# A change to a kernel

A Trainium2 kernel in raw Bass. Each change is traced through the code before it is run; then its result is given, and at the end why.

## The inputs

From the reference program:

~~~python
D_MODEL = 1024
BATCH = 1
SEQ = 512
DEPTH = 2
GRID_W = 64
CTX_LEN = 256
N_AB = (DEPTH + 1) // 2
N_C = DEPTH // 2
A_HEADS = 8
A_KV_HEADS = 2
A_HEAD_DIM = 64
A_WIDTH = A_HEADS * A_HEAD_DIM
A_KV_WIDTH = A_KV_HEADS * A_HEAD_DIM
WINDOW = 128
Q_BLOCK = WINDOW
ROPE_BASE = 10000.0
B_WIDTH = D_MODEL // 2
CONV_W = 3
AB_IN_WIDTH = 2 * A_WIDTH + 2 * A_KV_WIDTH + 4 * B_WIDTH
AB_OUT_WIDTH = A_WIDTH + B_WIDTH
C_HEADS = 8
C_KEY_DIM = 128
C_VAL_DIM = D_MODEL // C_HEADS
C_F_WIDTH = C_HEADS * C_KEY_DIM
C_I_WIDTH = C_HEADS * C_VAL_DIM
C_IN_WIDTH = 3 * C_F_WIDTH + 2 * C_I_WIDTH
CHUNK = 32
DEEPNORM_ALPHA = (2 * DEPTH) ** 0.25
DEEPNORM_BETA = (8 * DEPTH) ** -0.25
LN_EPS = 1e-5
RMS_EPS = 1e-6
N_EVEN = (DEPTH + 1) // 2
N_ODD = DEPTH // 2
HEAD_DIM = 64
ATT_HEADS = D_MODEL // (2 * HEAD_DIM)
ATT_WIDTH = ATT_HEADS * HEAD_DIM
ROPE_DIM = HEAD_DIM // 4
ROPE_THETA = 500000.0
DILATED_BRANCHES = ((128, 1), (512, 4), (2048, 16))
ATT_BLOCK = 128
NEG_INF = -1e30
def setup_inputs(seed=0):
    out = dict(first_inputs(seed))
    for name, value in second_inputs(seed + 1).items():
        if name != "x":
            out[name + "_2"] = value
    return out
def setup_inputs(seed=0):
    import zlib
    import numpy as np
    out = dict(_drawn_inputs(seed))
    spreads = {}
    factors = {'ctx': 3.771,
     'sink_ab': 64.0,
     'gnorm_c': 6.724,
     's5_a_re_2': 200.0,
     'rg_conv_b_2': 3.287,
     'rg_b_r_2': 62.602,
     'rg_b_i_2': 26.327,
     's5_a_im_2': 30.32,
     's5_log_dt_2': 36.08,
     's5_b_re_2': 42.248,
     's5_b_im_2': 40.176,
     's5_c_re_2': 41.632,
     's5_c_im_2': 40.872}
    for name, (base, spread) in spreads.items():
        noise = np.random.default_rng([zlib.crc32(name.encode()), seed]).standard_normal(out[name].shape)
        drawn = base * np.exp(spread * noise) if base else spread * noise
        out[name] = __import__('jax').numpy.asarray(drawn.astype(out[name].dtype))
    for name, factor in factors.items():
        out[name] = (out[name] * factor).astype(out[name].dtype)
    return out
~~~

## The kernel

This version passes the check below. Parts that the changes do not touch are left out, as marked.

~~~python
from contextlib import ExitStack
import numpy as np
import concourse.bass as bass
from concourse import mybir
F32 = mybir.dt.float32
U32 = mybir.dt.uint32
I32 = mybir.dt.int32
ALU = mybir.AluOpType
ACT = mybir.ActivationFunctionType
AX = mybir.AxisListType
P = 128
D = 1024
KD = D // P
L = 512
LC = 256
TL = L // P
TC = LC // P
LT = L + LC
HEADS = 8
DH = 64
AW = HEADS * DH
# ... lines 22 to 27 left out
WC = 256
WSLOTS = 3
HH = 2
# ... lines 31 to 33 left out
def table_layout():
# ... lines 35 to 37 left out
    at, out = 0, {}
# ... lines 39 to 100 left out
def program(nc, a, out, stop=99):
    lay, tw = table_layout()
    ctx = ExitStack()
    with ctx:
        sems = {}
        def sem(name):
            if name not in sems:
                sems[name] = ctx.enter_context(nc.semaphore(name))
            return sems[name]
# ... lines 110 to 116 left out
        def view(at, *dims, name="part"):
            made_views[0] += 1
            t = nc.alloc_sbuf_tensor_at(f"{name}{made_views[0]}", [P, *dims], F32, offset=base + 4 * at)
            return t[(slice(None),) * (1 + len(dims))]
# ... lines 121 to 124 left out
        IDENT, ONES = tab("ident"), tab("ones")
        VEC = view(take_words(256), 256, name="vectors")
        MOD = view(take_words(96), 2, 24, 2, name="mods")
# ... lines 128 to 131 left out
        GT = view(gt_at, 2, D, name="gate_rows")
# ... lines 133 to 135 left out
        HT = view(ht_at, KD, LT, name="acts")
# ... lines 137 to 143 left out
        filled = sem("psum_filled")
        emptied = {"v": sem("dve_emptied"), "a": sem("act_emptied")}
        units, order, by_engine = {}, [], {"v": 0, "a": 0}
# ... lines 147 to 150 left out
        released = []
        w = work
        AQ = view(w, 4, LT, name="a_q")
        AKV = view(w + 3072, 2, LT, name="a_kv")
        AY = view(w + 4608, KD, LT, name="a_y")
        AGA, AGB = AY[:, 0:4, :], AY[:, 4:8, :]
        AU = view(w + 10752, 4, LT + 4, name="a_u")
# ... lines 158 to 168 stand in the diff
        SC = view(w + 20752, KD, 32, name="silu_cond")
        PICK = tab("pick")
        assert w + 21008 <= 53100
        hg = [[view(w + 6144 * b + 1536 * k, HH, LT, name=("h_z", "h_t", "h_k", "h_p")[k]) for b in range(2)] for k in range(4)]
# ... lines 173 to 176 left out
        HSC = [view(at, TL * HH, P, name="h_scores") for at in (bc_at, w + 19456)]
# ... lines 178 to 184 left out
        assert w + 20480 <= 53100, free
        STEPS = [(hb, d) for hb in range(HEADS // HH) for d in range(2)]
        LAST = len(STEPS) - 1
        G_UNITS = [("g", c, part) for c in range(4) for part in range(2)]
        products = {}
        def c_slots(st):
            hb, d = STEPS[st]
            units = [("z", st + 1, part) for part in range(3)] if st + 1 < len(STEPS) else []
            if hb + 1 < HEADS // HH:
# ... lines 194 to 202 stand in the diff
        EU = view(w + 6144, 4, L, name="e_u")
        EPB = view(w + 8192, 2, L, name="e_probs")
        EPT = view(w + 9216, 2, L, name="e_probs_t")
        EOT = view(w + 10240, 2, AW, name="e_o")
# ... lines 207 to 301 left out
        def read_of(label):
            _, e, k = units[label]
            return emptied[e], k
        def product_filled(unit):
            return sem("products_filled"), products[unit] + 1
        def product_emptied(unit):
            return sem("products_emptied"), products[unit] + 1
        def product_bank(unit):
            return obank[products[unit] % 2]
        def fill_of(label):
            return filled, units[label][0] + 1
        def bank(label):
            return ring[units[label][0] % 3]
# ... lines 315 to 340 left out
        def cols(wap, c0, n=WC, k0=0, kt=KD):
            return [(0, n, wap[k0 * P:(k0 + kt) * P, c0:c0 + n].rearrange("(k p) n -> p k n", p=P))]
        AB_GATES = (("ga", 768), ("gb", 2816))
        AB_BETWEEN = (("bg", 1792), ("xb", 1280), ("cg", 2304))
# ... lines 345 to 369 stand in the diff
        for u, unit in enumerate(a_woven):
            place = min(A_PLACES - 1, A_PLACES * (2 * sum(a_costs[:u]) + a_costs[u]) // (2 * sum(a_costs)))
            AB_FILL.setdefault(2 * place, []).append(unit)
        mod_no = {}
        def att_blocks(kind, qt):
            if kind == "A":
                b = [(L, TL, None), (L + P, TL + 1, None)]
                if qt < TL:
                    if qt > 0:
                        b.append(((qt - 1) * P, qt - 1, tab("win_lo")))
                    b.append((qt * P, qt, None))
# ... lines 381 to 418 left out
        def _(pe):
            def take(label, engine):
                n = len(order)
                if n >= 3:
                    e, k = units[order[n - 3]][1:]
                    pe.wait_ge(emptied[e], k)
                by_engine[engine] += 1
                units[label] = (n, engine, by_engine[engine])
                order.append(label)
                return ring[n % 3]
            def chunk(pieces, kt=KD):
                n = len(chunks)
                s = n % WSLOTS
                chunks.append((pieces, kt))
                wcount[s] += 16 * len(pieces)
                pe.wait_ge(wload[s], wcount[s])
                return WR[:, s]
# ... lines 436 to 440 left out
            def gemm_f(name, wt, c0, n, ctx_on, eng, lat_on=True, pieces=None, lhs=None, rhs=HT):
                wv = chunk(pieces or cols(wt, c0, n))
# ... lines 443 to 543 left out
            def gemm_t(name, wt, c0, tiles, eng, act=HT, kts=(KD,)):
                groups = [g for g in (range(0, 4), range(4, 6)) if g.start < tiles]
                if len(kts) > 1:
                    ps = take(name + ".t0", eng)
                    k0 = 0
                    for ci, kt in enumerate(kts):
                        wv = chunk(cols(wt, c0, WC, k0, kt), kt)
# ... lines 551 to 562 left out
                wv = chunk(cols(wt, c0))
# ... lines 564 to 578 left out
            def mod_rows(l, j):
                mod_no[l, j] = len(chunks)
                wv = chunk(cols(a["w_ada"][l], j * WC))
                ps = take(f"mr{l}.{j}", "a")
                for k in range(KD):
                    q = 32 * (k % 4)
                    last = pe.matmul(ps[q:q + 32, 0:WC], SC[:, k, :], wv[:, k, :], start=k < 4, stop=k >= 4)
                last.then_inc(filled, 1)
                used_with_unit()
            def mod_turn(l, j):
                pe.wait_ge(*read_of(f"mr{l}.{j}"))
                ps = take(f"mod{l}.{j}", "a")
                for m in range(2):
                    last = pe.matmul(ps[:, 2 * m:2 * m + 2], MR[:, j % 2, m * P:(m + 1) * P], PICK, start=True, stop=True)
                last.then_inc(filled, 1)
            def mod_run(l, j0, j1):
                for j in range(j0, j1):
                    mod_rows(l, j)
# ... lines 597 to 610 stand in the diff
                    qt, place = divmod(i, HEADS)
                    h = HEAD[kind][place]
# ... lines 613 to 615 left out
                    elif what == "scores" and i % 2 == 0:
                        blocks = att_blocks(kind, qt)
                        both = [(take(f"{kind}s{i + x}", "a"), HEAD[kind][place + x]) for x in range(2)]
                        for b, (c0, _, mask) in enumerate(blocks):
# ... lines 620 to 650 left out
            pe.transpose(ps[:, 512:512 + 68], VR[0:68, 1, :], IDENT[0:68, 0:68]).then_inc(filled, 1)
# ... lines 652 to 654 left out
            mod_run(0, 0, 8)
            wab = a["w_in_ab"][0]
            def head_columns(at, c):
                return [(m * P + g * DH, DH, wab[:, at + (4 * g + 2 * c + m) * DH:at + (4 * g + 2 * c + m + 1) * DH]
                         .rearrange("(k p) n -> p k n", p=P)) for m in range(2) for g in range(2)]
            def head_rows(c):
                wt = a["w_out_ab"][0][:, c * WC:(c + 1) * WC]
                return [("rows", (64 * g, 64 * g + 64, 0, 4), wt[256 * g:256 * g + 256, :].rearrange("(k p) n -> p k n", p=DH)) for g in range(2)] + \
                    [("rows", (0, P, 4, KD), wt[AW:D, :].rearrange("(k p) n -> p k n", p=P))]
            for c in range(2):
# ... lines 665 to 673 stand in the diff
                ps = take(f"rope{c}", "v")
                for j, (src, i) in enumerate(tl):
                    last = pe.matmul(ps[:, j * L:(j + 1) * L], tab("rot_ax"), src[:, i, 0:L], start=True, stop=True)
# ... lines 677 to 689 stand in the diff
            def y_product(o, t, hi, lo):
                ts = slice(t * P, (t + 1) * P)
# ... lines 692 to 696 left out
            def y_unit(c, t):
                if t == 0:
                    parts_of["y", c] = split_chunk(f"y0.{c}", head_rows(c))
                ps = take(f"y0.{c}.{t}", "v")
                if c == 0:
                    pe.wait_ge(sem("y_lo"), t + 1)
                y_product(ps[:, 0:WC], t, *parts_of["y", c]).then_inc(filled, 1)
                if t == TL - 1:
# ... lines 705 to 717 stand in the diff
                    return
                nm, c, x, m = unit
                if x == 0 and m == 0:
                    parts_of[nm, c] = split_chunk(f"{nm}{c}", cols(wab, dict(AB_BETWEEN)[nm] + c * WC))
                hi, lo = parts_of[nm, c]
                t0, n = ((0, L), (L, LC))[x]
                ps = take(f"{nm}{c}.{x}{m}", "v")
# ... lines 725 to 744 left out
                last.then_inc(filled, 1)
                used_with_unit()
# ... lines 747 to 753 stand in the diff
            pe.wait_ge(*read_of("h1.3"))
            wc = a["w_in_c"][0]
            C_COLS = {"z": lambda key: 1024 * (1 + key % 2) + (key // 2) * WC, "q": lambda key: key * WC,
                      "i": lambda key: 3072 + key * WC, "g": lambda key: 4096 + key * WC}
# ... lines 758 to 786 stand in the diff
            def levels(st, i):
                d = STEPS[st][1]
                pe.wait_ge(sem("hg_w"), 7 * st + i + 1)
                ps = take(f"lv{st}.{i}", "v")
                W = HW[(7 * st + i) % 2]
# ... lines 792 to 806 left out
            def s5_rows():
# ... lines 808 to 810 left out
                pe.transpose(ps[:, 0:64], SROW[0:64, :], IDENT[0:64, 0:64]).then_inc(filled, 1)
            def turn_heads(hb, ps):
                pe.wait_ge(sem("c_y"), hb + 1)
                for j in range(HH):
                    for t in range(TL):
                        h = HH * hb + j
# ... lines 817 to 841 stand in the diff
                    for j, ch in enumerate(chs):
                        for h in range(HH):
                            o = (HH * j + h) * P
                            last = pe.transpose(ps[:, o:o + P], HZ[b][:, h, ch * P:(ch + 1) * P], IDENT)
# ... lines 846 to 851 left out
                for part, chs in enumerate((seq[0:4], seq[4:5])):
                    pe.wait_ge(*read_of(f"kt{st}.{part}"))
# ... lines 854 to 941 left out
            for c in range(2):
                wv = chunk(cols(we, 3 * AW + c * WC))
# ... lines 944 to 1097 left out
            for nm, wt in (("r", a["rg_w_r_2"][0]), ("i", a["rg_w_i_2"][0])):
                wv = chunk([(0, WC, wt.rearrange("h (k p) j -> p (h k) j", p=P))])
# ... lines 1100 to 1115 left out
        def _(sp):
# ... lines 1117 to 1122 left out
            for n, (pieces, kt) in enumerate(chunks):
                if n == 10:
                    sp.dma_start(TAB[:, TAB_FIRST:tw], a["tables"][:, TAB_FIRST:tw]).then_inc(sem("tables_in"), 16)
                if n >= WSLOTS:
                    sp.wait_ge(*released[n - WSLOTS])
# ... lines 1128 to 1135 left out
        def _(act):
# ... lines 1137 to 1143 left out
            def hi_upto(name):
                while made["a"] <= split_no[name]:
                    i = made["a"]
                    made["a"] += 1
                    slot, kt, w_hi, loaded, count_, by, done, _ = splits[i]
                    if by == "v":
                        continue
                    act.wait_ge(loaded, count_)
                    if i >= 2 and i != split_no["em1.0"]:
                        act.wait_ge(*released[split_chunks[i - 2]])
                    act.activation(w_hi[:, 0:kt, :], WR[:, slot, 0:kt, :], ACT.Copy).then_inc(done, 1)
# ... lines 1155 to 1164 left out
            for t in range(6):
                act.wait_ge(*fill_of(f"h0.{t}"))
                act.activation(HT[:, :, t * P:(t + 1) * P], bank(f"h0.{t}")[:, :].rearrange("p (k c) -> p k c", k=KD),
                               ACT.Copy).then_inc(emptied["a"], 1)
            def mod_row_copy(l, j):
                act.wait_ge(*fill_of(f"mr{l}.{j}"))
                if j >= 2:
                    act.wait_ge(*fill_of(f"mod{l}.{j - 2}"))
                act.activation(MR[:, j % 2, :], bank(f"mr{l}.{j}")[:, 0:WC], ACT.Copy).then_inc(emptied["a"], 1)
            def mod_columns(l, j):
                act.wait_ge(*fill_of(f"mod{l}.{j}"))
                for m in range(2):
                    g = 24 * l + 2 * j + m
                    ins = act.activation(MOD[:, l, 2 * j + m, :], bank(f"mod{l}.{j}")[:, 2 * m:2 * m + 2], ACT.Identity,
                                         bias=VEC[:, V_BADA + g:V_BADA + g + 1])
                ins.then_inc(emptied["a"], 1)
            def mod_run(l, j0, j1):
                for j in range(j0, j1):
                    mod_row_copy(l, j)
# ... lines 1184 to 1194 stand in the diff
            act.wait_ge(*fill_of("h0.5"))
            for i in range(2 * KD):
                t0, t1 = ((0, L), (L, LT))[i // KD]
                act.wait_ge(sem("h0_made"), i + 1)
                act.activation(H_HI[:, i % KD, t0:t1], HT[:, i % KD, t0:t1], ACT.Copy).then_inc(sem("h_hi"), 1)
            hi_upto("q1")
# ... lines 1201 to 1227 stand in the diff
                    qt, place = divmod(i, HEADS)
                    h = HEAD[kind][place]
# ... lines 1230 to 1232 left out
                    elif what == "scores":
# ... lines 1234 to 1249 left out
                    elif what == "turn" and i % 2 == 0:
# ... lines 1251 to 1255 left out
                        act.activation(PT[:, i % 2, 0:nb * P], ps[:, 0:nb * P], ACT.Copy).then_inc(emptied["a"], 1)
            def y_hi(qt):
                ts = slice(qt * P, (qt + 1) * P)
# ... lines 1259 to 1285 stand in the diff
            for unit in Y_AFTER:
                woven(unit)
# ... lines 1288 to 1290 left out
            def h1_tile(t):
                act.wait_ge(*fill_of(f"h1.{t}"))
                j = 0 if t < TL else 1
                for k in range(KD):
                    ins = act.activation(HT[:, k, t * P:(t + 1) * P], bank(f"h1.{t}")[:, k * P:(k + 1) * P], ACT.Identity,
                                         bias=MOD[:, 1, k, j:j + 1], scale=MOD[:, 1, 8 + k, j:j + 1])
                ins.then_inc(emptied["a"], 1)
            hi_upto("yc0.2")
            ln_root(1, 0, 4)
# ... lines 1300 to 1306 stand in the diff
            act.dma_start(GN, a["gnorm_c"][0].rearrange("(p o) -> p o", o=1)).then_inc(sem("gn_in"), 16)
            def take_product(unit):
                kind, k, part = unit
                act.wait_ge(*product_filled(unit))
                ps = product_bank(unit)
                two = ps[:, :].rearrange("p (t c) -> p t c", t=2)
                if kind == "z" and part < 2:
                    ins = act.activation(HZ[k % 2][:, part, 0:L], ps[:, 0:L], ACT.Copy)
                elif kind == "z":
                    ins = act.activation(HZ[k % 2][:, :, L:LT], two, ACT.Copy)
                elif kind == "q":
                    ins = act.activation(HQ[k % 2][:, part, :], ps[:, 0:L], ACT.Silu)
                elif kind == "i":
                    ins = act.activation(HI[k % 2][:, 2 * part:2 * part + 2, :], two, ACT.Copy)
                else:
                    if unit == G_UNITS[0]:
                        act.wait_ge(sem("hg_w"), 7 * (LAST - 1))
                    ins = act.activation(CG[k][:, 2 * part:2 * part + 2, :], two, ACT.Silu)
                ins.then_inc(sem("products_emptied"), 1)
            DEC = [SM[:, 128 + 12 * b:140 + 12 * b] for b in range(2)]
            def log1p_exp(st):
# ... lines 1328 to 1330 left out
                act.activation(t[:, :, :], t[:, :, :], ACT.Ln, bias=ONES[:, 0:1]).then_inc(sem("hg_ln"), 1)
# ... lines 1332 to 1360 left out
            def s5_row_loads():
                act.wait_ge(*read_of(f"lv{LAST - 1}.6"))
# ... lines 1363 to 1367 left out
            def heads_hi(hb):
                act.wait_ge(*fill_of(f"cy{hb}"))
# ... lines 1370 to 1397 stand in the diff
                    act.wait_ge(*fill_of(f"kt{st}.{part}"))
                    act.activation(HKT[part][:, :, :], bank(f"kt{st}.{part}")[:, 0:n * P].rearrange("p (h c) -> p h c", h=n),
                                   ACT.Copy).then_inc(emptied["a"], 1)
                level_exp(7 * st + 2)
                between(0)
                if st == LAST:
# ... lines 1404 to 1425 left out
            act.wait_ge(*fill_of(f"oi{LAST}"))
# ... lines 1427 to 1433 left out
            for k, nm in enumerate(("re", "im")):
                act.dma_start(SCRAW[k], a[f"s5_c_{nm}_2"][0].rearrange("(i g) c p -> (g c) i p", i=4)).then_inc(sem("s5_c_in"), 16)
                act.dma_start(SBRAW[k], a[f"s5_b_{nm}_2"][0].rearrange("(j g) p c -> (g p) j c", g=2)).then_inc(sem("s5_b_in"), 16)
# ... lines 1437 to 1478 left out
            def s5_weights(k):
                act.wait_ge(*fill_of(f"sw{k}1"))
                act.activation(SWT[k][:, 8:16, :], bank(f"sw{k}1")[:, :].rearrange("p (j c) -> p j c", j=8),
                               ACT.Copy).then_inc(emptied["a"], 1)
# ... lines 1483 to 1487 left out
            for c in range(2):
                act.wait_ge(*fill_of(f"eu{c}"))
                act.activation(U_TOK[:, 8 * c:8 * c + 8, :, :].rearrange("p j s c -> p s j c"),
                               bank(f"eu{c}")[:, :].rearrange("p (s j c) -> p s j c", s=CH, j=8), ACT.Copy).then_inc(emptied["a"], 1)
            for k in range(2):
                s5_weights(k)
            for k in range(2):
                act.activation(SBR4[k][:, :, :, :], SBB[k].unsqueeze(2).to_broadcast([P, PAIRS, CH, SC_]),
                               ACT.Copy).then_inc(sem("s5_rep"), 1)
# ... lines 1497 to 1504 left out
            def e_woven(unit):
                if unit[0] == "ev":
                    _, c, t = unit
                    act.wait_ge(*fill_of(f"ev{c}.{t}"))
                    act.activation(EV[:, t, c * WC:(c + 1) * WC], bank(f"ev{c}.{t}")[:, 0:WC], ACT.Copy).then_inc(emptied["a"], 1)
# ... lines 1510 to 1519 left out
            def y_hi_e(t):
# ... lines 1521 to 1524 left out
                act.activation(E_HI[:, :, ts], EY[:, :, ts], ACT.Copy).then_inc(sem("ey_hi"), 1)
# ... lines 1526 to 1542 left out
            def x_hi_parts(index):
                for t in range(TL):
                    ts = slice(t * P, (t + 1) * P)
                    act.wait_ge(*read_of(f"n{index + 2}.{t}"))
                    act.activation(X_HI[:, :, ts], NT[:, :, ts], ACT.Copy).then_inc(sem("x_hi"), 1)
            def ffn(l, n):
                x_hi_parts(2 * l)
                for step, (what, half, c) in enumerate(ffn_steps()):
                    if what == "pair":
# ... lines 1552 to 1558 left out
                        act.activation(F_HI[c - HALVES[half][0]][:, :, :], FSG[:, q % 2], ACT.Copy).then_inc(sem("f_hi"), 1)
                    else:
                        if half == 0:
                            for g in range(2):
                                act.wait_ge(*fill_of(f"fm{l}0{c}.{g}"))
                                act.activation(FX[:, 2 * g:2 * g + 2, c * 512:(c + 1) * 512],
                                               bank(f"fm{l}0{c}.{g}")[:, :].rearrange("p (t c) -> p t c", t=2), ACT.Copy).then_inc(emptied["a"], 1)
# ... lines 1566 to 1580 left out
            act.activation(SM[:, 216:224], SM[:, 216:224], ACT.Ln, bias=ONES[:, 0:1]).then_inc(sem("lam_ln"), 1)
            def gate(nm, h, dst, func, scale, bias):
                act.wait_ge(*fill_of(f"rg{nm}{h}"))
# ... lines 1584 to 1606 left out
            def out_hi(t):
                act.wait_ge(sem("rg_out"), t + 1)
                act.activation(R_HI[:, t, :], RM[:, t, :], ACT.Copy).then_inc(sem("rg_out_hi"), 1)
# ... lines 1610 to 1619 left out
            hi_upto("om1.0")
            for t in range(TL):
                out_squares(2, "om", 0, t, RJ)
            hi_upto("om1.1")
# ... lines 1624 to 1627 left out
        @block.vector
# ... lines 1629 to 1641 stand in the diff
                    ps = bank(f"{name}{t}")
                    j = 0 if t < TL else 1
                    for k in range(KD):
                        ins = dve.tensor_scalar(HT[:, k, t * P:(t + 1) * P], ps[:, k * P:(k + 1) * P], MOD[:, l, 8 + k, j:j + 1],
                                                MOD[:, l, k, j:j + 1], ALU.mult, ALU.add)
                    ins.then_inc(emptied["v"], 1)
            def join_part(label, c, t0, nt, tmp):
                dve.wait_ge(*fill_of(label))
                gate = GT[:, 0 if t0 < TL else 1, c * WC:(c + 1) * WC].unsqueeze(1).to_broadcast([P, nt, WC])
                xs = X[:, t0:t0 + nt, c * WC:(c + 1) * WC]
                ins = dve.tensor_tensor(tmp[:, 0:nt, :], bank(label)[:, 0:nt * WC].rearrange("p (t c) -> p t c", t=nt), gate, ALU.mult)
# ... lines 1653 to 1690 left out
            dve.wait_ge(*read_of("mod0.7"))
            for j, label, t0, t1 in ((0, "h0.3", 0, L), (1, "h0.5", L, LT)):
                dve.wait_ge(*read_of(label))
# ... lines 1694 to 1701 stand in the diff
            lat_u = lambda c: AU[:, 2 * c:2 * c + 2, 1:1 + L]
            ctx_u = lambda c: AU[:, 2 * c:2 * c + 2, L + 3:L + 3 + LC]
            def two(ps, n):
                return ps[:, 0:2 * n].rearrange("p (m t) -> p m t", m=2)
            cosb = lambda n: tab("cos_ax").unsqueeze(1).to_broadcast([P, n, L])
            sinb = lambda n: tab("sin_ax").unsqueeze(1).to_broadcast([P, n, L])
# ... lines 1708 to 1719 left out
            def conv_part(i, x):
                s0, n, d0 = ((0, L, 0), (L + 2, LC, L))[x]
                acc = ACV[:, i % 2, d0:d0 + n]
                wcol = lambda j: VEC[:, V_CONV + 4 * j + i:V_CONV + 4 * j + i + 1]
                link(dve.tensor_scalar(acc, AU[:, i, s0:s0 + n], wcol(0), None, ALU.mult))
                for j in (1, 2):
# ... lines 1726 to 1734 stand in the diff
                        dve.wait_ge(sem(f"x_again{c}"), 16)
                    join_part(f"y0.{c}.{t}", c, t, 1, ATMP)
                    return
                nm, c, x, m = unit
                i = 2 * c + m
                t0, n = ((0, L), (L, LC))[x]
                label = f"{nm}{c}.{x}{m}"
                if nm == "bg" and c == 0 and x == 0 and m == 0:
# ... lines 1743 to 1745 left out
                if nm == "bg":
                    ins = dve.tensor_tensor(AGB[:, i, t0:t0 + n], AGB[:, i, t0:t0 + n], ps, ALU.mult)
                else:
                    u = AU[:, i, 1:1 + L] if x == 0 else AU[:, i, L + 3:L + 3 + LC]
                    ins = dve.tensor_copy(u, ps) if nm == "xb" else dve.tensor_tensor(u, u, ps, ALU.mult)
# ... lines 1751 to 1757 stand in the diff
            def add_window(qt, scores):
                if qt >= TL:
# ... lines 1760 to 1764 left out
                elif qt == 0:
# ... lines 1766 to 1825 left out
            dve.wait_ge(sem("ctx_again"), 16)
# ... lines 1827 to 1834 stand in the diff
            QS = 128.0 ** -0.5
# ... lines 1836 to 1851 left out
                        dve.tensor_tensor_scan(HP[b][:, h, 0:L], tab("chunk"), HT_[b][:, h, 0:L], 0.0, ALU.mult, ALU.add)
                        last = dve.tensor_tensor_scan(HP[b][:, h, L:LT], tab("chunk", 0, LC), HT_[b][:, h, L:LT], 0.0, ALU.mult, ALU.add)
# ... lines 1854 to 1860 left out
                        dve.tensor_tensor_scan(HP[b][:, h, 1:L], HT_[b][:, h, 0:L - 1], tab("chunk", 1, L), 0.0, ALU.add, ALU.mult)
                        last = dve.tensor_tensor_scan(HP[b][:, h, L + 1:LT], HT_[b][:, h, L:LT - 1], tab("chunk", 1, LC), 0.0, ALU.add, ALU.mult)
# ... lines 1863 to 1968 left out
                dve.wait_ge(*read_of(f"cy{hb}"))
# ... lines 1970 to 1975 stand in the diff
                dve.wait_ge(*product_emptied(("q", hb, 1)))
# ... lines 1977 to 1998 left out
                else:
                    dve.wait_ge(sem("s5_dt_in"), 16)
                    dve.tensor_copy(SROW[32:48, :].rearrange("j (g p) -> j g p", g=2),
                                    SM[32:48, 240:242].unsqueeze(2).to_broadcast([16, 2, DH])).then_inc(sem("s5_dt_rows"), 1)
# ... lines 2003 to 2108 left out
            def scaled_diag(n, t, diag):
                dve.wait_ge(sem("x_roots"), 4 * (n - 1) + t + 1)
                link(dve.reciprocal(PRE_INV(t), PRE_INV(t)))
                dve.tensor_scalar(diag[:, t, :], IDENT, PRE_INV(t), None, ALU.mult).then_inc(sem("norm_diag"), 1)
            def normed(n, t, dst, v0):
                dve.wait_ge(*fill_of(f"n{n}.{t}"))
                dve.tensor_tensor(dst[:, :, t * P:(t + 1) * P], bank(f"n{n}.{t}")[:, :].rearrange("p (k c) -> p k c", k=KD),
                                  VEC[:, v0:v0 + 8].unsqueeze(2).to_broadcast([P, KD, P]), ALU.mult).then_inc(emptied["v"], 1)
# ... lines 2117 to 2316 left out
            def hi_upto(name):
                while made["v"] <= split_no[name]:
                    i = made["v"]
                    made["v"] += 1
                    slot, kt, w_hi, loaded, count_, by, done, _ = splits[i]
                    if by == "a":
                        continue
                    dve.wait_ge(loaded, count_)
                    dve.wait_ge(*released[split_chunks[i - 2]])
                    dve.tensor_copy(w_hi[:, 0:kt, :], WR[:, slot, 0:kt, :]).then_inc(done, 1)
# ... lines 2327 to 2329 left out
            def ffn(l, i, count):
# ... lines 2331 to 2335 left out
                at = 0
# ... lines 2337 to 2442 left out
        def _(pool):
# ... lines 2444 to 2463 left out
            for i in range(2 * KD):
                t0, t1 = ((0, L), (L, LT))[i // KD]
                pool.wait_ge(sem("h_hi"), i + 1)
                pool.tensor_tensor(H_LO[:, i % KD, t0:t1], HT[:, i % KD, t0:t1], H_HI[:, i % KD, t0:t1], ALU.subtract).then_inc(sem("h_lo"), 1)
            lo_upto("cg1")
            for qt in range(6):
# ... lines 2470 to 2474 left out
                pool.wait_ge(sem("y_hi"), qt + 1)
# ... lines 2476 to 2530 left out
            def x_lo_parts(index):
                for t in range(TL):
                    ts = slice(t * P, (t + 1) * P)
                    pool.wait_ge(sem("x_hi"), TL * index + t + 1)
                    pool.tensor_tensor(X_LO[:, :, ts], NT[:, :, ts], X_HI[:, :, ts], ALU.subtract).then_inc(sem("x_lo"), 1)
            def ffn(l):
# ... lines 2537 to 2543 left out
                at = 0
# ... lines 2545 to 2606 left out
~~~

## The check

Each version is built for the chip and then run in the instruction-level simulator with its race detector on. The run must end, and the outputs must be finite and agree with the reference within bounds. A version can fail by a data race, a semaphore race, a deadlock, NaN or inf, wrong values, a read of memory that it has not written, or a refusal by the build. The simulator fills memory that was never written with NaN and refuses most reads of bytes that still belong to an earlier tile.

## Change 1, to the kernel above

~~~diff
--- before.py
+++ after.py
@@ -158,11 +158,10 @@
         AVT = view(w + 13840, 6, P, name="a_v")
         APB = view(w + 14608, 2, 640, name="a_probs")
         APT = view(w + 15888, 2, 640, name="a_probs_t")
-        AOT = view(w + 17168, 2, AW, name="a_o")
         ACV = view(w + 18192, 2, LT, name="a_conv")
         ROT = view(w + 14608, 2, L, name="rot")
         TAB_FIRST = lay["pick"][1]
-        DG = view(w + 14608, KD, P, name="gate_diag_")
+        DG = view(w + 17168, KD, P, name="gate_diag_")
         VR = view(w, 2, P, name="vec_rows")
         MR = view(w + 19728, 2, WC, name="mod_rows_")
         ATMP = view(w + 20240, 2, WC, name="a_tmp")
@@ -194,9 +193,13 @@
                 units += [("iq"[d == 0], hb + 1, part) for part in range(2 if d == 0 else 3)]
             else:
                 units += G_UNITS[3:] if d else G_UNITS[:3]
-            places = range(8) if st == LAST else (0, 1, 2, 4, 7) if len(units) == 5 else (0, 1, 2, 3, 5, 7)
-            placed = dict(zip(places, units))
-            return [placed.get(i) for i in range(8)]
+            halves = [unit + (half,) for unit in units for half in range(2)]
+            if st == LAST:
+                share = (2, 2, 2, 2, 2, 0, 0, 0)
+            else:
+                share = (2, 2, 2, 1, 1, 1, 1, 0) if len(units) == 5 else (2, 2, 2, 1, 2, 1, 2, 0)
+            at = [sum(share[:i]) for i in range(9)]
+            return [halves[at[i]:at[i + 1]] for i in range(8)]
         EQK = view(w, 8, L, name="e_qk")
         EY = view(w + 16384, KD, L, name="e_y")
         EV = view(w + 4096, TL, AW, name="e_v")
@@ -345,25 +348,29 @@
         AB_UNITS = [(nm, c, x, m) for nm, _ in AB_BETWEEN for c in range(2) for x in range(2) for m in range(2)]
         Y_UNITS = [("y", c, t) for c in range(4) for t in range(TL)]
         Y_AFTER = Y_UNITS[-3:]
-        MOD_FIRST = 9
-        a_woven = []
+        MODS = [(0, j) for j in range(8, 12)] + [(1, j) for j in range(12)]
+        MODS_AHEAD, MODS_LATE = 5, 4
+        a_woven, mods_left = [], list(range(MODS_AHEAD, len(MODS) - MODS_LATE))
         for nm, c, x, m in AB_UNITS:
             a_woven.append((nm, c, x, m))
             if (nm, c, x) == ("cg", 1, 1):
-                a_woven += [("y_hi", 2 * m), ("y_hi", 2 * m + 1)]
-            if (nm, c, x, m) == ("cg", 1, 1, 1):
-                a_woven.insert(-2, ("x_again",))
-            if (x, m) == (1, 1):
-                a_woven.append(("mod", sum(u[0] == "mod" for u in a_woven)))
+                a_woven += [("x_again",)] * m + [("y_hi", 2 * m), ("y_hi", 2 * m + 1)]
+            elif (x, m) == (1, 1):
+                a_woven.append(("mod", mods_left.pop(0)))
+            if nm == "bg":
+                a_woven += {(0, 0, 0): [("gate_diag", 0)], (0, 0, 1): [("gate", 0)],
+                            (0, 1, 0): [("gate_diag", 1)], (0, 1, 1): [("gate", 1)]}.get((c, x, m), [])
         for unit in Y_UNITS[:-3]:
             a_woven.append(unit)
-            if unit[2] == TL - 1:
-                a_woven.append(("mod", sum(u[0] == "mod" for u in a_woven)))
-        a_woven.append(("last_mod",))
+            if unit[2] == TL - 1 and mods_left:
+                a_woven.append(("mod", mods_left.pop(0)))
+            if unit == ("y", 2, TL - 1):
+                a_woven += [("ctx_again",), ("last_mod",)]
+        assert not mods_left
         def fill_cost(unit):
-            if unit[0] in ("y_hi", "last_mod", "x_again"):
+            if unit[0] in ("y_hi", "last_mod", "x_again", "ctx_again", "gate_diag"):
                 return 0
-            return 2 * KD if unit[0] == "mod" else 3 * KD * (2 if unit[0] != "y" and unit[2] == 0 else 1)
+            return 2 * KD if unit[0] in ("mod", "gate") else 3 * KD * (2 if unit[0] != "y" and unit[2] == 0 else 1)
         A_PLACES = 24
         a_costs = [fill_cost(u) for u in a_woven]
         AB_FILL = {}
@@ -597,14 +604,17 @@
                     if j > j0:
                         mod_turn(l, j - 1)
                 mod_turn(l, j1 - 1)
-            def gate_rows(l, n):
-                for j in range(n):
-                    pe.wait_ge(sem(f"gate_diag{l}"), j + 1)
-                    ps = take(f"gate{l}.{j}", "a")
-                    for h in range(2):
-                        last = pe.matmul(ps[:, h * 512:(h + 1) * 512], ONES, DG[:, 4 * h:4 * h + 4, :],
-                                         start=True, stop=True)
-                    last.then_inc(filled, 1)
+            def mod_next(s):
+                if s:
+                    mod_turn(*MODS[s - 1])
+                mod_rows(*MODS[s])
+            def gate_row(l, j):
+                pe.wait_ge(sem(f"gate_diag{l}"), j + 1)
+                ps = take(f"gate{l}.{j}", "a")
+                for h in range(2):
+                    last = pe.matmul(ps[:, h * 512:(h + 1) * 512], ONES, DG[:, 4 * h:4 * h + 4, :],
+                                     start=True, stop=True)
+                last.then_inc(filled, 1)
             def attention(kind, q_of, k_of, v_of, PB, PT, fill=None):
                 n = NT_ATT[kind] * HEADS
                 for what, i in att_events(n, FILLS[kind]):
@@ -665,9 +675,9 @@
                 split_f(f"q{c}", head_columns(0, c),
                         "a", True, H_HI, H_LO, "a", None if c else sem("h_lo"))
             split_f("kv", cols(wab, 512), "a", True, H_HI, H_LO)
-            mod_run(0, 8, 12)
+            mod_next(0)
             split_f("ga0", head_columns(768, 0), "a", True, H_HI, H_LO)
-            gate_rows(0, 2)
+            mod_next(1)
             pe.wait_ge(sem("tables_in"), 32)
             pe.wait_ge(*read_of("kv.ctx"))
             for c, tl in enumerate(([(AQ, 0), (AQ, 1)], [(AQ, 2), (AQ, 3)], [(AKV, 0)])):
@@ -677,13 +687,16 @@
                 last.then_inc(filled, 1)
                 if c == 0:
                     split_f("ga1", head_columns(768, 1), "a", True, H_HI, H_LO)
+                    mod_next(2)
                 if c == 1:
                     split_f("gb0", cols(wab, 2816), "a", True, H_HI, H_LO)
+                    mod_next(3)
             ps = take("vtok", "a")
             for t in range(6):
                 last = pe.transpose(ps[:, t * P:(t + 1) * P], AKV[:, 1, t * P:(t + 1) * P], IDENT)
             last.then_inc(filled, 1)
             split_f("gb1", cols(wab, 2816 + WC), "a", True, H_HI, H_LO)
+            mod_next(4)
             pe.wait_ge(*read_of("vtok"))
             pe.wait_ge(sem("roped"), 3)
             parts_of = {}
@@ -705,13 +718,13 @@
                     used_with_unit()
             def between(unit):
                 if unit[0] == "mod":
-                    if unit[1]:
-                        mod_turn(1, unit[1] - 1)
-                    mod_rows(1, unit[1])
+                    mod_next(unit[1])
                     return
+                if unit[0] == "gate":
+                    gate_row(0, unit[1])
                 if unit[0] == "last_mod":
-                    mod_turn(1, MOD_FIRST - 1)
-                if unit[0] in ("y_hi", "last_mod", "x_again"):
+                    mod_turn(*MODS[-MODS_LATE - 1])
+                if unit[0] in ("gate", "gate_diag", "y_hi", "last_mod", "x_again", "ctx_again"):
                     return
                 if unit[0] == "y":
                     y_unit(*unit[1:])
@@ -747,7 +760,6 @@
             for t in range(TL):
                 pe.wait_ge(sem("x1_ready"), t + 1)
                 turn_tiles("h1.", X, (t,), "va"[t % 2])
-            mod_run(1, MOD_FIRST, 12)
             if stop <= 1:
                 return
             pe.wait_ge(*read_of("h1.2"))
@@ -758,29 +770,34 @@
             C_PARTS = {"z": 3, "q": 2, "i": 3, "g": 2}
             c_weights = {}
             def product(unit):
+                product_half(unit, 0)
+                product_half(unit, 1)
+            def product_half(unit, half):
                 kind, key, part = unit
-                if part == 0:
-                    c_weights[kind, key] = chunk(cols(wc, C_COLS[kind](key)))
+                if half == 0:
+                    if part == 0:
+                        c_weights[kind, key] = chunk(cols(wc, C_COLS[kind](key)))
+                    n = products[unit] = len(products)
+                    if n >= 2:
+                        pe.wait_ge(sem("products_emptied"), n - 1)
+                n = products[unit]
                 wv = c_weights[kind, key]
-                n = products[unit] = len(products)
-                if n >= 2:
-                    pe.wait_ge(sem("products_emptied"), n - 1)
                 ps = obank[n % 2]
                 if kind in "zq" and part < 2:
-                    for k in range(KD):
+                    for k in range(KD // 2 * half, KD // 2 * (half + 1)):
                         last = pe.matmul(ps[:, 0:L], wv[:, k, part * P:(part + 1) * P], HT[:, k, 0:L],
                                          start=k == 0, stop=k == KD - 1)
                 elif kind == "z":
-                    for m in range(HH):
-                        for k in range(KD):
-                            last = pe.matmul(ps[:, m * LC:(m + 1) * LC], wv[:, k, m * P:(m + 1) * P], HT[:, k, L:LT],
-                                             start=k == 0, stop=k == KD - 1)
+                    for k in range(KD):
+                        last = pe.matmul(ps[:, half * LC:(half + 1) * LC], wv[:, k, half * P:(half + 1) * P], HT[:, k, L:LT],
+                                         start=k == 0, stop=k == KD - 1)
                 else:
-                    for j in range(2):
-                        t = 2 * part + j
-                        for k in range(KD):
-                            last = pe.matmul(ps[:, j * WC:(j + 1) * WC], HT[:, k, t * P:(t + 1) * P], wv[:, k, :],
-                                             start=k == 0, stop=k == KD - 1)
+                    t = 2 * part + half
+                    for k in range(KD):
+                        last = pe.matmul(ps[:, half * WC:(half + 1) * WC], HT[:, k, t * P:(t + 1) * P], wv[:, k, :],
+                                         start=k == 0, stop=k == KD - 1)
+                if half == 0:
+                    return
                 last.then_inc(sem("products_filled"), 1)
                 if part == C_PARTS[kind] - 1:
                     released.append((sem("products_filled"), n + 1))
@@ -817,25 +834,32 @@
                         last = pe.transpose(ps[:, j * L + t * P:j * L + (t + 1) * P], HO[:, t, h * P:(h + 1) * P], IDENT)
                 last.then_inc(filled, 1)
             product(("z", 0, 0))
+            mod_rows(1, 8)
             product(("z", 0, 1))
+            mod_next(13)
             for t in (4, 5):
                 pe.wait_ge(sem("x1_ready"), t + 1)
                 turn_tiles("h1.", X, (t,), "va"[t % 2])
-            gate_rows(1, 1)
             pe.wait_ge(*read_of("h1.4"))
             pe.wait_ge(*read_of("h1.5"))
             product(("z", 0, 2))
-            for kind in "qi":
-                for part in range(C_PARTS[kind]):
-                    product((kind, 0, part))
+            mod_next(14)
+            product(("q", 0, 0))
+            mod_next(15)
+            product(("q", 0, 1))
+            mod_turn(1, 11)
+            product(("i", 0, 0))
+            gate_row(1, 0)
+            product(("i", 0, 1))
+            product(("i", 0, 2))
             for st, (hb, d) in enumerate(STEPS):
                 b, q = st % 2, hb % 2
                 Q_, I_ = HQ[q], HI[q]
                 seq = hg_seq(d)
                 slots = c_slots(st)
                 def between(i):
-                    if slots[i]:
-                        product(slots[i])
+                    for kind, key, part, half in slots[i]:
+                        product_half((kind, key, part), half)
                 pe.wait_ge(sem("hg_ks"), st + 1)
                 for part, chs in enumerate((seq[0:4], seq[4:5])):
                     ps = take(f"kt{st}.{part}", "a")
@@ -1184,11 +1208,13 @@
                     if j > j0:
                         mod_columns(l, j - 1)
                 mod_columns(l, j1 - 1)
-            def gate_tables():
-                for j in range(2):
-                    act.wait_ge(*fill_of(f"gate0.{j}"))
-                    ps = bank(f"gate0.{j}")
-                    act.activation(GT[:, j, :], ps[:, :], ACT.Copy).then_inc(emptied["a"], 1)
+            def gate_table(l, j):
+                act.wait_ge(*fill_of(f"gate{l}.{j}"))
+                act.activation(GT[:, j, :], bank(f"gate{l}.{j}")[:, :], ACT.Copy).then_inc(emptied["a"], 1)
+            def mod_next(s):
+                if s:
+                    mod_columns(*MODS[s - 1])
+                mod_row_copy(*MODS[s])
             act.wait_ge(sem("bada_ready"), 1)
             mod_run(0, 0, 8)
             hi_upto("q0")
@@ -1201,27 +1227,28 @@
             for c in range(2):
                 for x in (0, 1):
                     pair(f"q{c}" + (".lat", ".ctx")[x], AQ, c, x)
-                if c == 0:
-                    hi_upto("kv")
+                hi_upto(("kv", "ga0")[c])
             for x in (0, 1):
                 pair("kv" + (".lat", ".ctx")[x], AKV, 0, x)
-            mod_run(0, 8, 12)
-            hi_upto("ga0")
+            mod_next(0)
             hi_upto("ga1")
             for x in (0, 1):
                 pair("ga0" + (".lat", ".ctx")[x], AGA, 0, x, ACT.Silu)
-            gate_tables()
+            mod_next(1)
             hi_upto("gb0")
             for x in (0, 1):
                 pair("ga1" + (".lat", ".ctx")[x], AGA, 1, x, ACT.Silu)
+            mod_next(2)
             hi_upto("gb1")
             for x in (0, 1):
                 pair("gb0" + (".lat", ".ctx")[x], AGB, 0, x, ACT.Silu)
+            mod_next(3)
             act.wait_ge(*fill_of("vtok"))
             act.activation(AVT[:, :, :], ring[units["vtok"][0] % 3][:, 0:6 * P].rearrange("p (t c) -> p t c", t=6), ACT.Copy).then_inc(emptied["a"], 1)
             hi_upto("bg0")
             for x in (0, 1):
                 pair("gb1" + (".lat", ".ctx")[x], AGB, 1, x, ACT.Silu)
+            mod_next(4)
             def attention(kind, PB, PT, scale, sink, between, fill=None):
                 n = NT_ATT[kind] * HEADS
                 for what, i in att_events(n, FILLS[kind]):
@@ -1259,27 +1286,32 @@
                 act.wait_ge(sem("conv"), 6 if qt < TL else 8)
                 act.wait_ge(sem("A_normed"), qt + 1)
                 act.activation(Y_HI[:, :, ts], AY[:, :, ts], ACT.Copy).then_inc(sem("y_hi"), 1)
-            names = [f"{nm}{c}" for nm, _ in AB_BETWEEN for c in range(2)]
+            AB_NAMES = [nm for nm, _ in AB_BETWEEN]
+            names = [f"{nm}{c}" for nm in AB_NAMES for c in range(2)]
             def woven(unit):
                 if unit[0] == "mod":
-                    if unit[1]:
-                        mod_columns(1, unit[1] - 1)
-                    mod_row_copy(1, unit[1])
+                    mod_next(unit[1])
                 elif unit[0] == "last_mod":
-                    mod_columns(1, MOD_FIRST - 1)
+                    mod_columns(*MODS[-MODS_LATE - 1])
+                elif unit[0] == "gate":
+                    gate_table(0, unit[1])
                 elif unit[0] == "x_again":
                     act.wait_ge(*fill_of("cg1.11"))
                     for c in range(4):
                         cs = slice(c * WC, (c + 1) * WC)
                         act.dma_start(X[:, 0:TL, cs], a["x"][0][:, cs].rearrange("(t p) n -> p t n", p=P)).then_inc(sem(f"x_again{c}"), 16)
+                elif unit[0] == "ctx_again":
                     act.dma_start(X[:, TL:6, :], a["ctx"][0].rearrange("(t p) n -> p t n", p=P)).then_inc(sem("ctx_again"), 16)
                 elif unit[0] == "y_hi":
                     y_hi(unit[1])
                 elif unit[0] == "y":
-                    if unit[2] == 0:
+                    if unit[2] == 2:
                         hi_upto(f"y0.{unit[1] + 1}" if unit[1] < 3 else "yc0.0")
-                elif unit[2:] == (0, 0):
-                    hi_upto((names + ["y0.0"])[names.index(f"{unit[0]}{unit[1]}") + 1])
+                elif unit[0] == "cg" and unit[1] == 1:
+                    if unit[2:] == (1, 0):
+                        hi_upto("y0.0")
+                elif unit[0] in AB_NAMES and unit[2:] == (0, 0):
+                    hi_upto(names[names.index(f"{unit[0]}{unit[1]}") + 1])
             attention("A", APB, APT, 0.125, True, lambda i: None, woven)
             for qt in range(4, 6):
                 y_hi(qt)
@@ -1300,7 +1332,6 @@
             hi_upto("yc0.3")
             h1_tile(1)
             h1_tile(3)
-            mod_run(1, MOD_FIRST, 12)
             ln_root(2, 4, 6)
             if stop <= 1:
                 return
@@ -1370,28 +1401,32 @@
                 act.activation(C_HI[:, HH * hb:HH * hb + HH, :], bank(f"cy{hb}")[:, :].rearrange("p (j t) -> p j t", j=HH),
                                ACT.Copy, scale=GN).then_inc(sem("cy_hi"), 1)
             take_product(("z", 0, 0))
+            mod_row_copy(1, 8)
             take_product(("z", 0, 1))
+            mod_next(13)
             h1_tile(5)
-            act.wait_ge(*fill_of("gate1.0"))
-            ps = bank("gate1.0")
-            act.activation(GT[:, 0, :], ps[:, :], ACT.Copy).then_inc(emptied["a"], 1)
             take_product(("z", 0, 2))
             keys(0)
+            mod_next(14)
             log1p_exp(0)
-            for part in range(2):
-                take_product(("q", 0, part))
+            take_product(("q", 0, 0))
+            mod_next(15)
+            take_product(("q", 0, 1))
+            mod_columns(1, 11)
             take_product(("i", 0, 0))
             state_factors(0)
             level_exp(0)
             level_exp(1)
+            gate_table(1, 0)
             take_product(("i", 0, 1))
             take_product(("i", 0, 2))
             for st, (hb, d) in enumerate(STEPS):
                 more = st + 1 < len(STEPS)
                 slots = c_slots(st)
                 def between(i):
-                    if slots[i]:
-                        take_product(slots[i])
+                    for kind, key, part, half in slots[i]:
+                        if half:
+                            take_product((kind, key, part))
                 if st:
                     act.wait_ge(*fill_of(f"su{st - 1}.1"))
                 for part, n in enumerate((4 * HH, HH)):
@@ -1629,13 +1664,10 @@
         def _(dve):
             ch_ = Chain(dve, "dve_chain")
             link = ch_.link
-            def gate_diag(l, n):
-                for j in range(n):
-                    if j:
-                        dve.wait_ge(*fill_of(f"gate{l}.{j - 1}"))
-                    dve.tensor_tensor(DG[:, :, :], IDENT.unsqueeze(1).to_broadcast([P, KD, P]),
-                                      MOD[:, l, 16:24, j].unsqueeze(2).to_broadcast([P, KD, P]),
-                                      ALU.mult).then_inc(sem(f"gate_diag{l}"), 1)
+            def gate_diag(l, j):
+                dve.tensor_tensor(DG[:, :, :], IDENT.unsqueeze(1).to_broadcast([P, KD, P]),
+                                  MOD[:, l, 16:24, j].unsqueeze(2).to_broadcast([P, KD, P]),
+                                  ALU.mult).then_inc(sem(f"gate_diag{l}"), 1)
             def modulated(l, name, tiles):
                 for t in tiles:
                     dve.wait_ge(*fill_of(f"{name}{t}"))
@@ -1694,8 +1726,6 @@
                 for k in range(KD):
                     dve.tensor_scalar(HT[:, k, t0:t1], HT[:, k, t0:t1], MOD[:, 0, 8 + k, j:j + 1], MOD[:, 0, k, j:j + 1],
                                       ALU.mult, ALU.add).then_inc(sem("h0_made"), 1)
-            dve.wait_ge(*read_of("mod0.11"))
-            gate_diag(0, 2)
             for i in range(4):
                 for e in (0, L + 1, L + 2, LT + 3):
                     dve.memset(AU[:, i, e:e + 1], 0.0)
@@ -1726,9 +1756,18 @@
                     link(dve.scalar_tensor_tensor(out=acc, in0=AU[:, i, s0 + j:s0 + j + n], scalar=wcol(j), in1=acc,
                                                   op0=ALU.mult, op1=ALU.add))
                 dve.tensor_tensor(AGB[:, i, d0:d0 + n], acc, AGB[:, i, d0:d0 + n], ALU.mult).then_inc(sem("conv"), 1)
+            AB_NAMES, conv_left = [nm for nm, _ in AB_BETWEEN], []
             def ab_unit(unit):
-                if unit[0] in ("mod", "y_hi", "last_mod", "x_again"):
+                if unit[0] == "gate_diag":
+                    if unit[1]:
+                        dve.wait_ge(*fill_of("gate0.0"))
+                    else:
+                        dve.wait_ge(*read_of("mod0.11"))
+                    gate_diag(0, unit[1])
+                if unit[0] not in AB_NAMES + ["y"]:
                     return
+                while conv_left:
+                    conv_part(*conv_left.pop(0))
                 if unit[0] == "y":
                     _, c, t = unit
                     if t == 0:
@@ -1751,7 +1790,7 @@
                 ins.then_inc(emptied["v"], 1)
                 dve.wait_ge(*read_of(label))
                 if nm == "cg":
-                    conv_part(i, x)
+                    conv_left.append((i, x))
             def dil_row(qt):
                 off = P * (qt * (qt + 1) // 2)
                 return tab("dil", off, off + (qt + 1) * P)
@@ -1827,8 +1866,6 @@
             layer_norm(1, "x1", 0, 4, 32, lambda t: join_part(f"yc0.{t}", t, 4, 2, ATMP))
             modulated(1, "h1.", (0, 2))
             layer_norm(2, "x1", 4, 6, 32)
-            dve.wait_ge(*read_of("mod1.11"))
-            gate_diag(1, 1)
             if stop <= 1:
                 return
             modulated(1, "h1.", (4,))
@@ -1970,6 +2007,8 @@
             MS = SM[:, 160:192].rearrange("p (t h) -> p t h", t=TL)
             abs_z(0)
             log_f_and_sums(0)
+            dve.wait_ge(*read_of("mod1.11"))
+            gate_diag(1, 0)
             state_operands(0)
             for st, (hb, d) in enumerate(STEPS):
                 more = st + 1 < len(STEPS)
~~~

### Trace

1. Hunks in order.
- AOT goes. DG moves from w+14608 to w+17168.
- c_slots deals half products.
- The fill list takes its mod units from MODS (16 entries), and gets gate, gate_diag and ctx_again units.
- PE gets mod_next and gate_row, and mod_next(0..4) is placed among the projections.
- PE `between` follows the new units. mod_run(1, 9..12) is removed before layer C.
- product is split into halves. The layer C prologue weaves mod_rows(1,8), mod_next(13..15), mod_turn(1,11) and gate_row(1,0).
- ACT mirrors each of these and shifts some hi_upto calls.
- DVE moves gate_diag for both layers and delays conv_part through conv_left.
- Touched: WR slots and wload, chunks/released, ring banks with filled/emptied, obank with products_filled/products_emptied, MR, MOD, DG, GT.

2. DG space in layer A. KD*P = 1024 words, so w+17168 to w+18192. APT is 1280 words from w+15888 and ends at w+17168. ACV starts at w+18192. DG touches both neighbours exactly and overlaps neither. Uses of AOT in unprinted lines cannot be seen.

3. Do the MODS indices add up? MODS is (0,8..11) at 0..3 and (1,0..11) at 4..15. mods_left is range(5, 12), seven entries. AB units pop at (1,1) for bg0, bg1, xb0, xb1 and cg0, because cg1 takes the `if` arm, which makes five. y c=0 and c=1 pop two more. `assert not mods_left` holds. last_mod is MODS[-5] = MODS[11] = (1,7), which is correct. In the prologue mod_rows(1,8) is MODS[12]. mod_next(13) turns (1,8) and makes rows (1,9), mod_next(14) turns 9 and makes 10, and mod_next(15) turns 10 and makes 11. mod_turn(1,11) closes the chain. ACT lists the same labels in the same order.

4. MR is double-buffered by j%2. Does the layer change at (0,11) to (1,0) lose protection, since `if j >= 2` does not hold for j=0? The previous user of slot 0 is (0,10), read by mod_turn(0,10) in mod_next(3). PE fills mr1.0 in mod_next(4), later in its program order. The Trainium skill's TensorE page says matmuls complete in program order, so `fill_of("mr1.0")` covers that read. For (1,1) in slot 1, (0,11) is turned before mr1.0. No hazard there.

5. Gate 0. DVE waits on read_of("mod0.11"), which ACT supplies in mod_next(4) before attention. gate_diag 1 waits for fill of gate0.0 before rewriting DG. PE takes gate0.0 and gate0.1 in the woven list and ACT copies each. The y joins that read GT come later in that list or after it. The engines agree on the order.

6. Half products. For "zq" with part < 2, half 0 covers k 0..3 with start at k=0, and half 1 covers k 4..7 with stop at k=7. Other PE matmuls between the halves write ring banks, while this group stays in obank. For part 2 of z, or for i and g, the halves fill disjoint columns, each with its own start. The second start clears bits over the bank, but the first group is already finished, so its data stay. Shares: five units give ten halves and share sums to 10. Six give twelve, and 2+2+2+1+2+1+2 = 12. ACT takes a product only when half is 1. At LAST there are five units at most, matching 10. This part holds.

7. Weight chunks in the layer C prologue. The loader is:
`if n >= WSLOTS: sp.wait_ge(*released[n - WSLOTS])`
so `released` is a list read by chunk number, and position k must hold the release of chunk k. `released = []` starts it. The product code appends only at the last part: `if part == C_PARTS[kind] - 1: released.append((sem("products_filled"), n + 1))`. mod_rows takes its own chunk and ends with `used_with_unit()`. Does the append order still equal the chunk order?

8. Let c be the z chunk. All earlier chunks are released by then.
- product(("z",0,0)): chunk c, slot c%3. Part is 0, so no append.
- mod_rows(1,8): chunk c+1, then used_with_unit() after fill of mr1.8.
- product(("z",0,1)): reads wv of chunk c, no append.
- mod_next(13): mod_turn(1,8), then mod_rows(1,9) takes chunk c+2, then used_with_unit().
- product(("z",0,2)): reads chunk c, then appends products_filled.

The body of used_with_unit is in left-out lines. It takes no argument and is called directly after a unit's `then_inc(filled, 1)`. Its role as the ring-side counterpart of the printed append is the reading that fits the list. Under it released[c] is the fill of mr1.8, released[c+1] is the fill of mr1.9, and released[c+2] is products_filled for z. Even if it indexed its own chunk, the printed append could not land at c once later entries exist.

9. Consequence. Chunk c+3 is the mr1.10 weights, from mod_next(14), and it goes to slot (c+3)%3 = c%3, which holds the z weights. SP waits on released[c], satisfied when mr1.8 is filled. PE still has eight fp32 matmuls of z(0,1) reading that slot, then mr1.9, then waits on `sem("x1_ready")` for tiles 4 and 5, the transposes, and the z(0,2) matmuls. SP first issues chunk c+2, whose wait released[c-1] is older, then c+3. No wait orders this DMA after z(0,1) or z(0,2). The DMA write and the PE reads touch the same WR bytes unordered.

10. Is there an accidental order? SP has only the printed table load at n==10 and the released waits; its lines after the wait are left out. PE's `pe.wait_ge(wload[s], wcount[s])` for c+3 comes after z(0,2), so it guards only the new reader. The old program had no chunk between z parts: z, then q, then i, each released before the next took one. In the woven layer A list, mods follow (1,1) and t == TL-1, after the last use, so the order held there.

11. The same fault repeats at q. product(("q",0,0)) takes chunk c+4, mod_next(15) takes c+5 and appends first, then q(0,1) appends. released[c+4] is mr1.11's fill, so the load of c+7 may overwrite q weights early. In the step loop the halves stay in unit order and no mod is woven, so nothing new arises.

12. Remaining places. PE's gate_row(1,0) waits for gate_diag1, which waits for mod1.11. ACT produces that after q(0,1) without needing state_operands, so no cycle shows. MR at w+19728..20240 lies inside HSC[1], w+19456..20480, but score fills come after mod_turn(1,11) in PE order. Whether DG at w+17168 meets a layer C buffer depends on left-out lines. conv_left drains before the next AB or y unit. y_hi waits for conv 6 or 8, and the first y unit drains the last ones, so nothing is stuck in the printed part.

13. Weighing. The layout and counts hold, and no deadlock is seen. The z-weight slot is handed to the loader on the completion of mr1.8 while two z products still have to read it. That missing order exists on every schedule, so the race detector should object. Wrong products would be a secondary effect. Forecast: a data race on WR between the SP weight load and PE's z product.

Verdict before the run: it fails with a data race (chance of passing: 7 in 100).

### Result

The version failed with a data race.

~~~text
RaceCondition: Single-core race (core 0)
WRITE(weights_raw9_57) without proper synchronization with prior op READ(weights_raw9_57) which is PE instruction #2666, but this WRITE is only synchronized with PE instructions through #2665. The current op is SDMA packets on HWDGE queue of SP (qSPDynamicHW) engines 0,1,2,3,4,5,6,7,8,9,10,11,12,13,14,15 (#88 on engine 0).
Prior Instruction I-3311 :  PE Matmult out=[dt.float32@obank1_set:[[512, 128], [1, 512]]] in=[dt.float32@acts8_56_set:[[6144, 128], [1, 512]], dt.float32@weights_raw9_57_set+4224:[[6144, 128], [1, 128]]] start_tensor_calc=True stop_tensor_calc=False tile_size=(128, 128) tile_position=(0, 0) 
Current Instruction I-10802 :  SP DMACopy wait:S[psum_filled]>=212 out=[dt.float32@weights_raw9_57_set+4096:[[6144, 128], [256, 8], [1, 256]]] in=[dt.float32@in_w_ada_set+3148288:[[3072, 128], [393216, 8], [1, 256]]] queue=qSPDynamicHW mode=Copy oob_is_err=True cce_op=AluOpType.bypass single_packet=False ant_dge_precooked=True  update:S[weights2]+=16
~~~

## Trying a fix

Steps 8 and 9 found it: `in_w_ada` at 3148288 is mr1.10, `psum_filled` 212 is mr1.8's fill, and offset 4224 is z(0,1)'s first read. Repair: the product chunk must reserve its `released` entry when taken, which mends step 11's q as well.

~~~diff
--- before.py
+++ after.py
@@ -777,10 +777,11 @@
                 if half == 0:
                     if part == 0:
-                        c_weights[kind, key] = chunk(cols(wc, C_COLS[kind](key)))
+                        c_weights[kind, key] = len(released), chunk(cols(wc, C_COLS[kind](key)))
+                        released.append(None)
                     n = products[unit] = len(products)
                     if n >= 2:
                         pe.wait_ge(sem("products_emptied"), n - 1)
                 n = products[unit]
-                wv = c_weights[kind, key]
+                place, wv = c_weights[kind, key]
                 ps = obank[n % 2]
                 if kind in "zq" and part < 2:
@@ -801,5 +802,5 @@
                 last.then_inc(sem("products_filled"), 1)
                 if part == C_PARTS[kind] - 1:
-                    released.append((sem("products_filled"), n + 1))
+                    released[place] = (sem("products_filled"), n + 1)
             def levels(st, i):
                 d = STEPS[st][1]
~~~

The mr1.10 load now waits for `products_filled` 3, after z(0,2); q's successor waits for 5. Each wait names work that precedes the new chunk's first use on PE, so no cycle arises. The reservation needs every earlier chunk released when z is taken, which likely holds in the left-out lines. The larger risk is a hidden second fault, such as DG at w+17168 meeting a layer C buffer. Chance of passing: 72 in 100.

The patched version passed the check.

The pass confirms the pairing of release entries with chunks and shows no second fault behind the first; it was not run on a chip. The patch cures the fault: the slot of each product chunk is handed over at the last product that reads it, and the weave stays. What is given up is the early start of loads into those slots, and of the loads that SP issues behind them. That every earlier chunk was registered by then rested on left-out lines, and q's entry was not tested alone.

## Why change 1 failed

The rule comes from the kernel: `sp.wait_ge(*released[n - WSLOTS])` reads `released` by chunk number, so the entry at a chunk's position must name that chunk's last read or work ordered after it. Before the change no printed line took a chunk between a product's first and last part, so append order matched chunk order.

A chip can be harmed: no semaphore orders the load after these reads. Wrong values there were not run.

The trace in hindsight. Steps 7 to 9 decided it, down to the early release and the load that used it. Step 8 rested on the left-out body of `used_with_unit`; the wait in the message supports its reading. Step 2 left unseen uses of the removed buffer open, and step 12 left DG against the layer C buffers open; both versions were built, so no line that was built still names that buffer, and the pass of the patched version closes the second for the simulator only. Step 11's second instance follows from the same appends. The failing run stopped before showing it, and the patched version lacks it because `product_half` reserves an entry for every kind.

To carry over. When a unit that takes its own weight chunk is woven between the parts of a product sharing one chunk, check that the release list, read by chunk number, still holds at each chunk's position a wait that is satisfied no earlier than that chunk's last read.
